# A change to a kernel

A Trainium2 kernel in raw Bass. Each change is traced through the code before it is run; then its result is given, and at the end why.

## The inputs

From the reference program:

~~~python
D_MODEL = 1024
BATCH = 1
SEQ = 2048
DEPTH = 1
GRID_W = 64
CTX_LEN = 256
DN_HEADS = 4
DN_HEAD_DIM = 128
DN_WIDTH = DN_HEADS * DN_HEAD_DIM
DN_CHUNK = 64
DN_CONV_W = 3
HY_WIDTH = 256
HY_BANDS = 16
HY_EMB = 1 + 2 * HY_BANDS
HY_ORDER = 64
HY_CONV_W = 3
HY_TARGET = 1e-2
HY_FAST = 0.3
HY_SLOW = 1.5
SC_WIDTH = 256
SC_CONV_W = 3
N_BRANCH = 3
A_COLS = 4 * DN_WIDTH + 4 * DN_HEADS
B_OFF = A_COLS
C_OFF = B_OFF + 3 * HY_WIDTH
G_OFF = C_OFF + 3 * SC_WIDTH
N_IN = G_OFF + N_BRANCH * D_MODEL
N_EXPERTS = 16
CAPACITY_FACTOR = 2
EXPERT_FF = 768
NORM_EPS = 1e-6
kernel_name = "hybrid_deltanet_hyena_shortconv_ecmoe_diffusion"
~~~

The reference program's inputs, by name, type and shape:

~~~text
x: float32 [1, 2048, 1024]
c: float32 [1, 1024]
ctx: float32 [1, 256, 1024]
c_ctx: float32 [1024]
ada_w: float32 [1, 1024, 6144]
ada_b: float32 [1, 6144]
norm1_g: float32 [1, 1024]
norm2_g: float32 [1, 1024]
w_in: float32 [1, 1024, 6672]
dn_conv_w: float32 [1, 3, 1536]
dn_a_log: float32 [1, 2, 4]
dn_dt_bias: float32 [1, 2, 4]
dn_norm_g: float32 [1, 128]
hy_conv_w: float32 [1, 3, 768]
hy_conv_b: float32 [1, 768]
hy_w1: float32 [1, 33, 64]
hy_b1: float32 [1, 64]
hy_w2: float32 [1, 64, 64]
hy_b2: float32 [1, 64]
hy_w3: float32 [1, 64, 512]
hy_freq: float32 [1, 64]
hy_d_bias: float32 [1, 256]
sc_conv_w: float32 [1, 3, 256]
w_branch_a: float32 [1, 512, 1024]
w_branch_b: float32 [1, 256, 1024]
w_branch_c: float32 [1, 256, 1024]
w_out: float32 [1, 1024, 1024]
router_w: float32 [1, 1024, 16]
exp_w_gate: float32 [1, 16, 1024, 768]
exp_w_up: float32 [1, 16, 1024, 768]
exp_w_down: float32 [1, 16, 768, 1024]
final_norm_g: float32 [1024]
~~~

## The kernel

This version passes the check below. Parts that the changes do not touch are left out, as marked.

~~~python
import math
from contextlib import ExitStack
import numpy as np
import concourse.bass as bass
from concourse import mybir
F32 = mybir.dt.float32
U32 = mybir.dt.uint32
ALU = mybir.AluOpType
ACT = mybir.ActivationFunctionType
AXX = mybir.AxisListType.X
ds = bass.ds
P = 128
D = 1024
KD = D // P
# ... lines 15 to 22 left out
HW = 256
B_OFF = A_COLS
C_OFF = B_OFF + 3 * HW
G_OFF = C_OFF + 3 * HW
# ... lines 27 to 34 left out
NE, CAP, FF = 16, 256, 768
# ... lines 36 to 42 left out
T_SU, T_BLK, T_E0, T_E1, T_DIAG, T_ROW, T_PLACE, T_IOTA, T_IDX, N_RT = 0, 128, 256, 528, 800, 928, 1056, 1072, 1088, 1104
def shape_tables():
    i = np.arange(P)
    r, c = i[:, None], i[None, :]
    ui, li, su, sl = r <= c, r >= c, r < c, r > c
    tri = np.stack([ui, li, su, sl], 1).astype(np.float32)
    pair = (r == (c ^ 1)).astype(np.float32)
    lv = [(r // (2 * b) == c // (2 * b)) & (r // b != c // b) for b in LEVELS]
    lv = np.stack(lv, 1).astype(np.float32)
    n = FN * FN
    k, s, i2, row = i // 4, i // 2 % 2, i % 2, i[:, None]
    angle = lambda f, t: 2 * np.pi * ((f * t) % n) / n
    even = lambda t: np.where(t // FN % 2 == 0, 1.0, -1.0)
    def weights(t):
        t = t[..., None]
        return np.where(s == 0, np.cos(angle(k, t)), np.where(k == 0, even(t), -np.sin(angle(k, t))))
    m, q = np.arange(PAIRS)[None, :], row % FN
    kept = lambda t: np.where(t[..., None] % FN == m[..., None] + PAIRS * i2, weights(t), 0.0)
    fa = np.stack([kept(FR // 2 * row + m % 16), kept(np.where(row < FN, FR * q + m, (n - FR * q - -m % PAIRS) % n))], 1)
    fa = fa.reshape(P, 2, PAIRS // NB, NB, P)[:, :, BLOCKS].transpose(0, 2, 1, 3, 4)
    a2 = np.arange(FN)
    t = FR * a2[None, :] + m.T
    k3, s3 = k[:, None, None], s[:, None, None]
    fd = np.where(s3 == 0, np.cos(angle(k3, t)), np.where(k3 == 0, even(t), -np.sin(angle(k3, t))))
    fd = fd * np.where(k3 == 0, 1.0, 2.0) / n * (a2 % 2 == i2[:, None, None])
    top = lambda x, y: np.concatenate([np.concatenate(x, 1), np.concatenate(y, 1)], 0)
    turned = lambda x: np.concatenate([x[FN:], -x[:FN]], 0)
    n2, k2, j = np.arange(FN)[:, None], np.arange(FN)[None, :], np.arange(FK)[None, :]
    g = np.exp(-1j * angle(FN * n2, k2))
    gr, gi = g.real, g.imag
    inv = top([gr, -gi], [gi, gr])
    e0, e1 = np.exp(-1j * angle(FN * n2, j)), np.exp(-1j * angle(n2, FK + FN * j))
    none, last = np.zeros((FN, FK)), np.where(n2 % 2 == 0, 1.0, -1.0)
    second = lambda x: np.concatenate([last, x[:, 1:]], 1)
    p_z = top([e0.real, none, second(e0.imag), none], [none, e1.real, none, e1.imag])
    p_r = top([e0.real, none, second(e0.real), none], [none, e1.real, none, e1.real])
    p_i = top([e0.imag, none, e0.imag, none], [none, e1.imag, none, e1.imag])
    alone = np.where(row % FN == 0, 0.0, 1.0)
    p_inv = p_z.T * (1 + alone)
    gm = np.stack([top([gr, gi], [-gi, gr]), top([gr, gr], [-gi, -gi]), top([gi, gi], [gr, gr]), inv, turned(inv),
                   p_z, p_r, p_i * alone.T, p_inv, turned(p_inv) * alone], 1)
    pos = np.arange(SEQ, dtype=np.float64)
    t = pos / (SEQ - 1)
    bands = np.linspace(1e-4, 15, 16)
    ang = (2.0 * math.pi / SEQ) * pos[:, None] * bands
    feats = np.concatenate([t[:, None], np.cos(ang), -np.sin(ang)], 1).T
    deltas = np.abs(np.linspace(math.log(1e-2) / 1.5, math.log(1e-2) / 0.3, HW))
    win = np.exp(-t[:, None] * deltas)
    win2 = np.concatenate([win, win], 1)
    win2[0, HW:] = 0.0
    p, t, e = i, np.arange(17)[:, None], np.arange(NE)[None, :]
# ... lines 94 to 100 stand in the diff
            "t_fd": f(fd), "t_feat": f(feats), "t_win": f(win2), "t_rt": f(rt)}
def build(nc, A, out, stop=99):
    scr = lambda name, shape: nc.dram_tensor(name, shape, F32).ap()
    sz_d = scr("sz_d", (16, P, HEADS, P))
    kT_d, qT_d, kN_d, vN_d = [scr(n, (NCH, P, HEADS, P)) for n in ("kT_d", "qT_d", "kN_d", "vN_d")]
    o_d = [scr(n, (NCH, P, HEADS, P)) for n in ("of_d", "ob_d")]
    z_d = scr("z_d", (SEQ, HW))
    h_d = scr("h_d", (SEQ, 2 * HW))
    fa_d = scr("fa_d", (2, FK, 2, FN, HW))
    fb_d = scr("fb_d", (FK, 2, FN, HW))
    mg_d = scr("mg_d", (KD, P, SEQ))
    mod_d = scr("mod_d", (1, 4 * D))
    x1_d, h2_d = scr("x1_d", (SEQ, D)), scr("h2_d", (SEQ, D + NE))
    with ExitStack() as top:
        used = []
        def sem(name):
            used.append(nc.alloc_semaphore(name))
            return used[-1]
# ... lines 119 to 122 left out
        def sbt(stack, name, shape, dt=F32):
            return stack.enter_context(nc.sbuf_tensor(name, shape, dt))
        PS = [top.enter_context(nc.psum_tensor(f"bank{i}", [P, 512], F32)) for i in range(8)]
        settled = top.enter_context(nc.semaphore("settled"))
        def plainly(eng):
            eng.sem_inc(settled, 1)
        eye = sbt(top, "eye", [P, P])
        ones = sbt(top, "ones", [P, P])
        epst = sbt(top, "epst", [P, 1])
        cols = sbt(top, "cols", [P, N_ROWS])
        sh1 = sbt(top, "sh1", [P, KD, 2])
        gain1 = sbt(top, "gain1", [P, KD, 2])
        csil = sbt(top, "csil", [P, 2, KD])
        aff = sbt(top, "aff", [P, SEQ // P, NE])
        PH = top.enter_context(ExitStack())
        hT = sbt(PH, "hT", [P, KD, SEQ])
        gst = top.enter_context(ExitStack())
        hTc = sbt(gst, "hTc", [P, KD, CTX])
# ... lines 141 to 146 stand in the diff
            ada = sbt(st, "ada", [P, 4, KD, 512])
            mrow = sbt(st, "mrow", [2, 2, 512])
            cb, sqj = sbt(st, "cb", [P, 2, D]), sbt(st, "sqj", [P, 2, D])
            ss = sbt(st, "ss", [P, len(groups), 4])
            feat, win = sbt(st, "feat", [66, 2, TW]), sbt(st, "win", [P, 2, 4, TW])
            w1, w2, w3 = sbt(st, "w1", [66, P]), sbt(st, "w2", [P, P]), sbt(st, "w3", [P, 2, 2 * HW])
            arg, turns, hid1, hid2 = [sbt(st, n, [P, TW]) for n in ("arg", "turns", "hid1", "hid2")]
            rows_zero, rows_in, rows_T = sem("rows_zero"), sem("rows_in"), sem("rows_T")
            ada_in, ada_mm, mrow_ok, m_tr, gain_ok = [sem(f"ada_in{b}") for b in range(4)], sem("ada_mm"), sem("mrow_ok"), sem("m_tr"), sem("gain_ok")
            v_chain, cols_ok, sil_e, sil_ok = sem("v_chain_m"), sem("cols_ok"), sem("sil_e"), sem("sil_ok")
            w_zero, mw_in, f_in, win_in, f_st = sem("w_zero"), sem("mw_in"), [sem("f_in0"), sem("f_in1")], [sem("win_in0"), sem("win_in1")], [sem("f_st0"), sem("f_st1")]
            l_mm, l_arg, l_sin, l3_mm, l3_ok, f_ch = sem("l_mm"), sem("l_arg"), sem("l_sin"), sem("l3_mm"), sem("l3_ok"), sem("f_ch")
# ... lines 159 to 163 left out
            squares_to = lambda g: sum(t for t, _, _ in groups[:g + 1])
            def rows_of(g):
                return cb if g == 0 else ada[:, g - 1].rearrange("p (j e) c -> p j (e c)", e=2)
            def junk(j):
                return sqj[:, j % 2, :]
            with nc.Block() as block:
                @block.sync
                def _(sp):
                    sp.dma_start(eye[:, :], A["t_eye"]).then_inc(rows_in, 16)
                    for b in range(4):
                        sp.dma_start(ada[:, b], A["ada_w"][0, :, b * 512:(b + 1) * 512].rearrange("(k p) c -> p k c", p=P)).then_inc(ada_in[b], 16)
                    sp.dma_start(cb[:, :, :], A["ctx"][0].rearrange("(j p) c -> p j c", p=P)).then_inc(x_in[0], 16)
# ... lines 176 to 181 stand in the diff
                    pool.memset(ones[:, :], 1.0).then_inc(rows_zero, 1)
                    pool.memset(epst[:, :], EPS).then_inc(rows_zero, 1)
                    pool.memset(w1[:, :], 0.0).then_inc(w_zero, 1)
                    pool.memset(w2[:, :], 0.0).then_inc(w_zero, 1)
                    pool.memset(w3[:, :, :], 0.0).then_inc(w_zero, 1)
                    def load_feat(p):
                        for v in range(2):
                            c = 2 * p + v
                            pool.dma_start(feat[33 * v:33 * v + 33, p, :], A["t_feat"][:, c * TW:(c + 1) * TW]).then_inc(f_in[p], 16)
                    def load_win(c):
                        pool.dma_start(win[:, c % 2], A["t_win"][c * TW:(c + 1) * TW, :].rearrange("(j p) c -> p j c", p=P)).then_inc(win_in[c % 2], 16)
                    load_feat(0)
# ... lines 194 to 440 left out
        for Q, (tp, hp, kind) in enumerate(quads):
            first.append(len(units))
            units += [(2 * hp + r, kind, 2 * tp + 1 + c) for r, c in ((0, 0), (1, 1), (0, 1), (1, 0))]
            if with_ctx(Q):
                units += [(2 * hp, kind, 0), (2 * hp + 1, kind, 0)]
        NG = len(units)
        first.append(NG)
        quad_of = [Q for Q in range(NQ) for g in range(first[Q], first[Q + 1])]
        ctx_no = {Q: i for i, Q in enumerate(Q for Q in range(NQ) if with_ctx(Q))}
        width = lambda n: CTX if n == 0 else TW
        normed_units = [g for g, u in enumerate(units) if u[1] in (0, 1)]
        turned_units = [g for g, u in enumerate(units) if u[1] in (1, 2)]
        conv_units = [g for g, u in enumerate(units) if u[1] < 3]
        norm_no = {g: q for q, g in enumerate(normed_units)}
        turn_no = {g: r for r, g in enumerate(turned_units)}
# ... lines 456 to 462 stand in the diff
            cb, cx = sbt(st, "cb_d", [P, 3, TW]), sbt(st, "cx", [P, 2, CTX])
            tmp = sbt(st, "tmp", [P, TB, TW])
            sg = sbt(st, "sg", [P, TB, TW])
            yb = sbt(st, "yb", [P, YB, TW])
            s2 = sbt(st, "s2", [P, SB, TW])
            nat = sbt(st, "nat", [P, NTB, TW])
            wg = sbt(st, "wg", [P, KD, 16])
            gl, gT = sbt(st, "gl", [P, NCH, 16]), sbt(st, "gT", [16, 2, TW])
            dtb, alog = sbt(st, "dtb", [P, 8]), sbt(st, "alog", [P, 8])
            gx, ge, gt = [sbt(st, n, [P, NCH, 8]) for n in ("gx", "ge", "gt")]
# ... lines 473 to 479 stand in the diff
            conv1, conv2, conv3 = sem("conv1"), sem("conv2"), sem("conv3")
            clamp_ok, sig1, sig2, sig3 = sem("clamp_ok"), sem("sig1"), sem("sig2"), sem("sig3")
            y_ok, sq_ok, sum_mm, rn1, rn2 = sem("y_ok"), sem("sq_ok"), sem("sum_mm"), sem("rn1"), sem("rn2")
# ... lines 483 to 490 stand in the diff
                Q, i = quad_of[g], g - first[quad_of[g]]
                if i < 3:
                    return cb[:, i, :]
                return X(Q)[:, :] if i == 3 else cx[:, i - 4, :]
            def released(eng, g):
                if units[g][1] < 3:
                    eng.wait_ge(conv3, conv_no[g] + 1)
                else:
                    eng.wait_ge(conv1, g + 1)
            def places(g):
                h, kind, n = units[g]
                if kind == 3:
                    return [(n - 1) * 4]
                return [0, 18] if n == 0 else [2 + (n - 1) * 4]
            def yb_stored(g):
                return 16 * sum(len(places(v)) for v in range(g % YB, g + 1, YB) if units[v][1] != 2)
            def nat_stored(r):
                return 16 * sum(len(places(turned_units[v])) for v in range(r % NTB, r + 1, NTB))
            def in_turn(Q):
                late = list(range(first[Q - 1] + 2, first[Q])) if Q else []
                return (late[0:1], late[1:2], late[2:3], late[3:4]) if len(late) == 4 else (late[0:1], [], late[1:2], [])
            gate_groups = [(0, CTX)] + [(CTX + g * TW, TW) for g in range(NT)]
            with nc.Block() as block:
                @block.sync
                def _(sp):
# ... lines 516 to 522 stand in the diff
                        chunks = w // P
                        if kind in (0, 1):
                            sp.wait_ge(yn_ok, norm_no[g] + 1)
                        if kind == 3:
                            sp.wait_ge(y_ok, g + 1)
                        if kind != 2:
                            dst = (qT_d, kT_d, None, sz_d)[kind]
                            for c in places(g):
                                sp.dma_start(dst[c:c + chunks, :, h, :].rearrange("c p t -> p c t"),
                                             yb[:, g % YB, 0:w].rearrange("p (c t) -> p c t", t=P)).then_inc(yb_st[g % YB], 16)
                        if kind in (1, 2):
                            r = turn_no[g]
                            dst = (None, kN_d, vN_d)[kind]
                            sp.wait_ge(nat_ok, r + 1)
# ... lines 537 to 543 stand in the diff
                    sp.dma_start(tri[:, :, :], A["t_tri"]).then_inc(gw_in, 16)
                    for Q in range(1, RW):
                        load(Q)
                    done = 0
                    for Q in range(NQ):
                        while done < first[Q] - 4:
                            store(done)
                            done += 1
                        if Q + RW < NQ:
                            sp.wait_ge(c21_mm, Q + 1)
                            if with_ctx(Q):
                                sp.wait_ge(cx_mm, ctx_no[Q] + 1)
                            load(Q + RW)
# ... lines 557 to 564 left out
                def _(pe):
# ... lines 566 to 627 left out
                    for Q in range(NQ):
                        p = quads[Q][0]
                        late = in_turn(Q)
                        pe.wait_ge(raw_in[Q % RW], 16 * (Q // RW + 1))
# ... lines 632 to 689 left out
                def _(act):
                    act.preload_act_table_set("natural_log_exp_and_others")
                    def kept(dst, bank, mm, used, ok, Q):
# ... lines 693 to 695 left out
                        act.activation(dst[:, :], bank[:, :], ACT.Copy).then_inc(ok, 1)
# ... lines 697 to 705 left out
                    def gate_exps():
                        act.wait_ge(sums_mm, 1)
                        for i, dst in enumerate((egc, egc, erest, erest, etot, etot)):
                            d = i % 2
                            act.activation(dst[:, :, d * 4:d * 4 + 4], Y[:, i * 80:(i + 1) * 80].rearrange("p (c h) -> p c h", h=4),
# ... lines 711 to 816 left out
                def _(dve):
                    def sum1(Q):
                        dve.wait_ge(raw_in[Q % RW], 16 * (Q // RW + 1))
# ... lines 820 to 954 left out
                            token2(1)
                        behind(late[2])
                        summed(Q, 0, Y, y_mm, p1s, p1s_ok, c11_ok)
                        behind(late[3])
                        summed(Q, 1, X(Q), u3_mm, p5s, p5s_ok, c22_ok)
                        if Q + 1 < NQ:
                            sum3(Q + 1)
                        behind([first[Q]])
                        summed(Q, 2, Z, z_mm, u2s, u2s_ok, c12_ok)
                        if Q + 1 < NQ:
                            sum4(Q + 1)
                        behind([first[Q] + 1])
# ... lines 967 to 972 stand in the diff
        hst = top.enter_context(ExitStack())
        raw_h = far(hst, "raw_h", [P, 2, KD, 2 * P])
        raw_h_in, g_in = sem("raw_h_in"), sem("g_in")
        with ExitStack() as st:
            NL = len(LEVELS)
            lv, pair = sbt(st, "lv", [P, NL, P]), sbt(st, "pair", [P, P])
            big = lambda name, n: sbt(st, name, [P, n, HEADS, P])
            kT, qT, kN, vN, AT = big("kT", 4), big("qT", 4), big("kN", 4), big("vN", 4), big("AT", 4)
            gS, N2, T, TTF = big("gS", 2), big("N2", 2), big("T", 2), big("TTF", 2)
            E, Nc, E1, Tq, TTm = [sbt(st, n, [P, HEADS, P]) for n in ("E", "Nc", "E1", "Tq", "TTm")]
            S, R, V, O = big("S", 2), big("R", 2), big("V", 2), big("O", 4)
            lv_in, ldk, ldv, o_st = sem("lv_in"), [sem(f"ldk{q}") for q in range(4)], [sem(f"ldv{q}") for q in range(4)], [sem(f"o_st{q}") for q in range(4)]
# ... lines 985 to 1017 left out
            with nc.Block() as block:
                @block.sync
                def _(sp):
                    def load(it, e, bufs, ld):
                        for buf, src in bufs:
                            sp.dma_start(buf[:, e % 4, :, :], src[ds(chunk(it, e), 1), :, :, :].rearrange("a p h t -> p (a h) t")).then_inc(ld[e % 4], 16)
                    keys, values = ((kT, kT_d), (qT, qT_d)), ((kN, kN_d), (vN, vN_d))
                    for e in range(4):
                        load(0, e, keys, ldk)
# ... lines 1027 to 1029 left out
                    for e in range(4):
                        load(0, e, values, ldv)
                    for q in range(2):
                        c0 = B_OFF + q * HW
                        sp.dma_start(raw_h[:, q], A["w_in"][0, :, c0:c0 + HW].rearrange("(k p) c -> p k c", p=P)).then_inc(raw_h_in, 16)
                    sp.dma_start(gm[:, :, :], A["t_g"]).then_inc(g_in, 16)
                    def step(it, w, inverse, more):
                        es = (2 * w, 2 * w + 1)
                        if more:
                            for e in es:
                                sp.wait_ge(kS_mm, item(it, e))
                                load(it, e + 4, keys, ldk)
                        for e in es:
# ... lines 1043 to 1045 left out
                            if more:
                                load(it, e + 4, values, ldv)
# ... lines 1048 to 1324 left out
        gst.close()
        recycle()
        yst = top.enter_context(ExitStack())
# ... lines 1328 to 1330 left out
        with ExitStack() as st:
            raw = raw_h
# ... lines 1333 to 1346 left out
            raw_in, z_st = [sem("raw_in0_h"), sem("raw_in1_h")], [sem("z_st0"), sem("z_st1")]
# ... lines 1348 to 1358 left out
            def w(q, r, c):
                return raw[:, q % 2, 4 * c:4 * c + 4, r * P:(r + 1) * P]
# ... lines 1361 to 1388 left out
            with nc.Block() as block:
                @block.sync
                def _(sp):
                    def load_raw(q):
                        c0 = B_OFF + quads[q][1] * HW
                        sp.dma_start(raw[:, q % 2], A["w_in"][0, :, c0:c0 + HW].rearrange("(k p) c -> p k c", p=P)).then_inc(raw_in[q % 2], 16)
# ... lines 1395 to 1424 left out
                def _(pe):
# ... lines 1426 to 1437 left out
                    def mod_sums(q, place):
                        for b in sums_behind.get((q, place), ()):
# ... lines 1440 to 1443 left out
                    for q in range(NQ):
                        p, kind = quads[q]
                        if q >= 2:
                            pe.wait_ge(raw_in[q % 2], 16 * (q // 2))
# ... lines 1448 to 1484 left out
                def _(act):
                    def kept(dst, bank, mm, used, ok, q):
# ... lines 1487 to 1489 left out
                        act.activation(dst[:, :], bank[:, :], ACT.Copy).then_inc(ok, 1)
# ... lines 1491 to 1494 left out
                    def middle(q, i):
# ... lines 1496 to 1508 left out
                        dst = (at(x0T, q, i), at(zT, q, i), tmp[:, i % 2, :])[kind]
                        act.activation(dst, summand(q, i), ACT.Identity, bias=cols[:, R_HYB + kind * 2 + h:R_HYB + kind * 2 + h + 1],
# ... lines 1511 to 1548 left out
                def _(dve):
# ... lines 1550 to 1610 left out
                    def s1(q):
                        if q >= 2:
                            dve.wait_ge(raw_in[q % 2], 16 * (q // 2))
# ... lines 1614 to 1653 left out
                    for q in range(NQ + 1):
# ... lines 1655 to 1683 left out
                        for place in (2, 5, 6):
                            for b in sums_behind.get((q, place), ()):
# ... lines 1686 to 1702 left out
        with ExitStack() as st:
# ... lines 1704 to 1764 left out
        hst.close()
# ... lines 1766 to 1771 left out
        ost = top.enter_context(ExitStack())
# ... lines 1773 to 1775 left out
        with ExitStack() as st:
# ... lines 1777 to 1913 left out
        mst.close()
        wst = top.enter_context(ExitStack())
        raw_w = far(wst, "raw_w", [P, 2, KD, 2 * P])
        raw_in, bw_in = [sem("raw_in0"), sem("raw_in1")], [sem(f"bw_in{j}") for j in range(3)]
        branch_weights = [(0, 4, "w_branch_a"), (4, 2, "w_branch_b"), (6, 2, "w_branch_c")]
        with ExitStack() as st:
# ... lines 1920 to 1931 left out
            with nc.Block() as block:
                @block.sync
                def _(sp):
                    def load(b):
                        if b >= RD:
                            sp.wait_ge(d_mm, (b - RD + 1) * BE)
                        sp.dma_start(bb[:, b % RD], fb_d.rearrange("k r (i m) c -> (k r i) m c", i=2)[:, NB * b:NB * (b + 1), :]).then_inc(d_in[b % RD], 16)
                    load(0)
                    sp.dma_start(fd[:, NB:PAIRS, :], A["t_fd"][:, NB:PAIRS, :]).then_inc(fd_in, 16)
                    for b in range(1, RD):
                        load(b)
                    for b in range(NBLK):
                        if b + RD < NBLK:
                            load(b + RD)
# ... lines 1946 to 1949 left out
                        if b == NBLK - RD:
                            for q in range(2):
                                c0 = G_OFF + q * D
                                sp.dma_start(raw_w[:, q], A["w_in"][0, :, c0:c0 + 2 * P].rearrange("(k p) c -> p k c", p=P)).then_inc(raw_in[q], 16)
# ... lines 1954 to 2019 left out
        ost.close()
        if stop == 11:
            return
        with ExitStack() as st:
            raw = raw_w
# ... lines 2025 to 2041 left out
            def w(q, r, c):
                return raw[:, q % 2, 4 * c:4 * c + 4, r * P:(r + 1) * P]
# ... lines 2044 to 2058 left out
            with nc.Block() as block:
                @block.sync
                def _(sp):
                    for q, (k0, nk, name) in enumerate(branch_weights):
                        sp.dma_start(bw[:, k0:k0 + nk, :], A[name][0, :, 0:2 * P].rearrange("(k p) c -> p k c", p=P)).then_inc(bw_in[q], 16)
                    def load_raw(q):
                        _, cp, j = quads[q]
                        c0 = G_OFF + j * D + cp * 2 * P
                        sp.dma_start(raw[:, q % 2], A["w_in"][0, :, c0:c0 + 2 * P].rearrange("(k p) c -> p k c", p=P)).then_inc(raw_in[q % 2], 16)
# ... lines 2068 to 2097 left out
                def _(pe):
# ... lines 2099 to 2114 left out
                    for q in range(NQ):
                        p, cp, j = quads[q]
                        pe.wait_ge(raw_in[q % 2], 16 * (q // 2 + 1))
# ... lines 2118 to 2153 left out
                def _(act):
                    def kept(dst, bank, mm, ok, q):
                        act.wait_ge(mm, q + 1)
                        act.activation(dst[:, :], bank[:, :], ACT.Copy).then_inc(ok, 1)
# ... lines 2158 to 2178 left out
                def _(dve):
                    def gated(q, i):
                        dve.wait_ge(o_mm, 4 * q + i + 1)
                        dve.wait_ge(sg_ok[i], q + 1)
                        if quads[q][2] == 0:
                            if q >= 3:
                                dve.wait_ge(mg_st[i], 16 * (q // 3))
                            dst = mg[:, i, :]
                        else:
                            dst = sg[:, i, :]
                        dve.tensor_tensor(dst, sg[:, i, :], O(q, i)[:, :], ALU.mult).then_inc(pr_ok[i], 1)
# ... lines 2190 to 2197 left out
                    def s1(q):
                        dve.wait_ge(raw_in[q % 2], 16 * (q // 2 + 1))
# ... lines 2200 to 2294 left out
        wst.close()
# ... lines 2296 to 2298 left out
        far = lambda name, shape: top.enter_context(nc.sbuf_tensor(name, shape, F32, side="right"))
        rt, fgb, g2b = far("rt", [P, N_RT]), far("fgb", [P, D]), far("g2b", [P, D])
        with ExitStack() as st:
            XB, HB, NP = 4, 3, TILES // 2
            modb = sbt(st, "mods", [P, 2, D])
            rw = sbt(st, "rw", [P, KD, NE])
# ... lines 2305 to 2323 left out
            with nc.Block() as block:
                @block.sync
                def _(sp):
# ... lines 2327 to 2336 left out
                    sp.dma_start(rt[:, :], A["t_rt"]).then_inc(rt_in, 16)
# ... lines 2338 to 2357 left out
                def _(pe):
# ... lines 2359 to 2369 left out
                    def route(t):
# ... lines 2371 to 2375 left out
                        for k in range(KD):
                            last = pe.matmul(PS[6][:, 0:NE], h2T[:, t % 2, k, :], rw[:, k, :], start=(k == 0), stop=(k == KD - 1))
# ... lines 2378 to 2426 left out
                def _(dve):
# ... lines 2428 to 2459 left out
                    def softmax(t):
                        q = t % 2
                        dve.wait_ge(lg_mm, t + 1)
                        dve.reduce_max(mx[:, q, :], PS[6][:, 0:NE], axis=AXX).then_inc(mx_ch, 1)
# ... lines 2464 to 2502 left out
                def _(act):
                    act.preload_act_table_set("natural_log_exp_and_others")
                    def kept(dst, bank, mm, used, ok, m):
# ... lines 2506 to 2508 left out
                        act.activation(dst[:, :], bank[:, :], ACT.Copy).then_inc(ok, 1)
                    def exponent(t):
                        q = t % 2
                        act.wait_ge(mx_ch, t * 2 + 2)
                        act.activation(aff[:, t, :], PS[6][:, 0:NE], ACT.Exp, bias=mx[:, q, :], accum_out=sm[:, q, :]).then_inc(ex_ok, 1)
# ... lines 2514 to 2562 left out
                                pool.tensor_tensor(x1[:, q, :], x1[:, q, :], xt[:, 0, :], ALU.add).then_inc(xa_ok, 1)
                            else:
                                pool.tensor_tensor(half(x1[:, q], t, 1), half(x1[:, q], t, 1), half(xt[:, 1], t, 1), ALU.add).then_inc(xa_ok, 1)
                        shifted(2 * m)
                    shifted(TILES - 1)
        if stop == 13:
            return
        recycle()
        yst.close()
        PH.close()
        fst = top.enter_context(ExitStack())
        idxP = sbt(fst, "idxP", [P, 2, NE], U32)
# ... lines 2575 to 2585 stand in the diff
            raw = sbt(st, "raw_e", [P, 4, KD * FF])
            U1, U2, U4 = [sbt(st, n, [P, 4 * HF * P]) for n in ("U1", "U2", "U4")]
            xe, xeT = sbt(st, "xe", [P, 2, 2, D + NE]), sbt(st, "xeT", [P, KD, CAP])
            T1, T2, T4 = [sbt(st, n, [P, 4, P]) for n in ("T1_e", "T2_e", "T4_e")]
            hid = sbt(st, "hid_e", [P, FT, CAP])
            H1, H2, H4 = [sbt(st, n, [P, HF, P]) for n in ("H1", "H2", "H4")]
            sgm, gm = sbt(st, "sgm", [P, 2, HF, P]), sbt(st, "gm_e", [P, 4, HF, P])
            p1s, p5s, u2s = [sbt(st, n, [P, 512]) for n in ("p1s_e", "p5s_e", "u2s_e")]
            ye = sbt(st, "ye", [P, 2, D])
            idc = sbt(st, "idc", [P, 2, 2], U32)
            raw_in = [sem(f"raw_in{b}_e") for b in range(4)]
            p1_mm, p5_mm, u2_mm, y_mm, u3_mm, z_mm, c21_mm = [sem(n + "_e") for n in ("p1_mm", "p5_mm", "u2_mm", "y_mm", "u3_mm", "z_mm", "c21_mm")]
# ... lines 2598 to 2601 left out
            NM = 3 * NE
            LAST = NE - 1
# ... lines 2604 to 2609 left out
            lists_at = raw[:, 3, :]
            hotA = lists_at[:, 0:2048].rearrange("p (t e a) -> p t e a", e=8, a=16)
            hotB = lists_at[:, 2048:4096].rearrange("p (t e b) -> p t e b", e=8, b=16)
            least, slot, chosen = [lists_at[:, 4096 + r * 256:4352 + r * 256].rearrange("p (t e) -> p t e", e=NE) for r in range(3)]
            own, spread = [lists_at[:, 4864 + h * P:4992 + h * P].rearrange("p (e b) -> p e b", b=16) for h in range(2)]
            mask = lists_at[:, 5120:5632].rearrange("p (g t e) -> p g t e", g=2, e=NE)
            digf = lists_at[:, 5632:6144].rearrange("p (g t e) -> p g t e", g=2, e=NE)
            hits, cntB = [ye[:, 0, h * 512:h * 512 + 512].rearrange("p (b t) -> p b t", t=P) for h in range(2)]
            affS, thrB = ye[:, 1, 0:2 * P].rearrange("p (h t) -> p h t", t=P), ye[:, 1, 2 * P:3 * P]
            EARLY = 2
            EP = EARLY * 16
            earlyA, earlyB = [ye[:, 0, h * 512:h * 512 + 512].rearrange("p (t e a) -> p t e a", e=EARLY, a=16) for h in range(2)]
            def tokens(t):
# ... lines 2623 to 2625 left out
                return xs[:, :] if t == 6 else raw[:, slot, at * D:(at + 1) * D]
            X, Y, Z = lambda n: PS[(4, 7)[n % 2]], PS[5], PS[6]
            cols3 = lambda v: v[:, 0:HF * P].rearrange("p (f t) -> p f t", t=P)
            def w(n, r, c):
                return raw[:, n % 4, :].rearrange("p (k f) -> p k f", f=FF)[:, 4 * c:4 * c + 4, r * HF * P:(r + 1) * HF * P]
            def wd(n, r, c):
                return raw[:, n % 4, :].rearrange("p (k c) -> p k c", c=D)[:, r * HF:(r + 1) * HF, c * 512:(c + 1) * 512]
# ... lines 2633 to 2638 left out
            with nc.Block() as block:
                @block.sync
                def _(sp):
                    sp.dma_start(h2_d[:, D:D + NE].rearrange("(t p) e -> p t e", p=P), aff[:, :, :]).then_inc(aff_st, 16)
                    for n in range(NM):
# ... lines 2644 to 2648 left out
                        sp.dma_start(raw[:, n % 4, :].rearrange("p (k c) -> p k c", c=inner),
                                     A[name][0, n // 3, :, :].rearrange("(k p) c -> p k c", p=P)).then_inc(raw_in[n % 4], 16)
# ... lines 2651 to 2668 left out
                        load_tokens(t)
                    for t in range(4, TILES):
                        store_tokens(t)
                    sp.wait_ge(n_st, 16 * TILES)
                @block.vector
                def _(dve):
                    n = [0]
                    def link(ins):
                        n[0] += 1
                        ins.then_inc(d_ch, 1)
                        dve.wait_ge(d_ch, n[0])
                    def threshold():
# ... lines 2681 to 2700 stand in the diff
                        dve.tensor_copy(thrB[:, :], thr.to_broadcast([P, P])).then_inc(thrB_ok, 1)
                        for g, op in enumerate((ALU.is_gt, ALU.is_equal)):
                            for h in range(2):
                                dve.tensor_scalar(hits[:, 2 * g + h, :], affS[:, h, :], thr, 0.0, op, ALU.add, accum_out=cnt[:, 2 * g + h:2 * g + h + 1]).then_inc(cnt_ok, 1)
                        dve.wait_ge(cnt_ok, 4)
                        dve.tensor_copy(cntB[:, :, :], cnt[:, :].unsqueeze(2).to_broadcast([P, 4, P])).then_inc(cntB_ok, 1)
                        dve.wait_ge(thr_tr, 1)
                        limit = PS[2][:, 0:NE].unsqueeze(1).to_broadcast([P, TILES, NE])
                        for g, op in enumerate((ALU.is_gt, ALU.is_equal)):
                            dve.tensor_tensor(mask[:, g], aff[:, :, :], limit, op).then_inc(mask_ok, 1)
                        dve.wait_ge(pos_mm, 1)
                        link(dve.tensor_scalar(need[:, :], PS[3][:, TILES * NE:17 * NE], -1.0, float(CAP), ALU.mult, ALU.add))
                        dve.wait_ge(pos_mm, 2)
                    def digits(a, b):
                        of = lambda v: v[:, :, a:b]
                        tiles = lambda v: v[:, 0:TILES * NE].rearrange("p (t e) -> p t e", e=NE)
# ... lines 2717 to 2724 left out
                        link(dve.scalar_tensor_tensor(slot_e, chosen_e, -2.0 * CAP, slot_e, ALU.mult, ALU.add))
                        link(dve.tensor_scalar(slotu_e, slot_e, 2.0 * CAP, None, ALU.add))
# ... lines 2727 to 2730 left out
                    def early_one_hot():
                        shape = [P, TILES, EARLY, 16]
                        high, low = [digf[:, h, :, 0:EARLY].unsqueeze(3).to_broadcast(shape) for h in range(2)]
                        iota = rt[:, T_IOTA:T_IOTA + 16].unsqueeze(1).unsqueeze(1).to_broadcast(shape)
                        index = rt[:, T_IDX:T_IDX + TILES].unsqueeze(2).unsqueeze(3).to_broadcast(shape)
                        dve.tensor_tensor(earlyA, high, iota, ALU.is_equal).then_inc(hot_ok, 1)
                        dve.tensor_tensor(earlyB, low, iota, ALU.is_equal).then_inc(hot_ok, 1)
                        dve.wait_ge(hot_ok, 1)
                        dve.tensor_tensor(earlyA, earlyA, index, ALU.mult).then_inc(hot_ok, 1)
                    def one_hot(g):
                        if g == 1:
                            dve.wait_ge(list_mm, 2)
                        high, low = digf[:, 0, :, g * 8:(g + 1) * 8], digf[:, 1, :, g * 8:(g + 1) * 8]
                        index = rt[:, T_IDX:T_IDX + TILES].unsqueeze(2).to_broadcast([P, TILES, 8])
                        for a in range(16):
                            dve.scalar_tensor_tensor(hotA[:, :, :, a], high, float(a), index, ALU.is_equal, ALU.mult).then_inc(hot_ok, 1)
                        for b in range(16):
                            dve.tensor_scalar(hotB[:, :, :, b], low, float(b), None, ALU.is_equal).then_inc(hot_ok, 1)
                    def compacted(i):
# ... lines 2750 to 2754 left out
                        own_e = rt[0:n, T_DIAG:T_DIAG + n].rearrange("p (e b) -> p e b", b=16)
                        row = rt[0:n, T_ROW:T_ROW + P].rearrange("p (r b) -> p r b", b=16)
# ... lines 2757 to 2772 left out
                    digits(EARLY, NE)
# ... lines 2774 to 2777 left out
                    def sum1(n):
                        dve.wait_ge(raw_in[n % 4], 16 * (n // 4 + 1))
# ... lines 2780 to 2804 left out
                    def summed(n, dst, bank, mm, other, other_ok, ok):
                        dve.wait_ge(mm, n + 1)
                        dve.wait_ge(other_ok, n + 1)
                        if n % 3 == 2:
                            dve.tensor_tensor(dst, bank[:, :], other[:, :], ALU.add).then_inc(ok, 1)
                        else:
                            dve.tensor_tensor(dst, cols3(bank), cols3(other), ALU.add).then_inc(ok, 1)
# ... lines 2812 to 2925 left out
                    for e in range(NE):
# ... lines 2927 to 2934 left out
                def _(act):
# ... lines 2936 to 2941 left out
                    def kept(n, dst, bank, mm, used, ok):
# ... lines 2943 to 2945 left out
                        if n % 3 == 2:
                            act.activation(dst[:, :], bank[:, :], ACT.Copy).then_inc(ok, 1)
                        else:
                            act.activation(dst[:, 0:HF * P], bank[:, 0:HF * P], ACT.Copy).then_inc(ok, 1)
# ... lines 2950 to 3010 left out
                        sigmoid(e, 0, gm[:, 0], c11_ok)
                        sigmoid(e, 1, gm[:, 2], c22_ok)
                        sigmoid(e, 2, gm[:, 1], c12_ok)
                        sigmoid(e, 3, cols3(X(3 * e)), c21_mm)
                        sums_kept(3 * e + 1)
                        to_sbuf(e + 1)
                        sums_kept(3 * e + 2)
                    last_expert()
                @block.tensor
                def _(pe):
                    def threshold():
# ... lines 3022 to 3030 stand in the diff
                        pe.wait_ge(cntB_ok, 1)
                        for g in range(2):
                            for h in range(2):
                                pe.matmul(PS[3 + g][:, 0:17 * NE], cntB[:, 2 * g + h, :], rt[:, (T_E0, T_E1)[h]:(T_E0, T_E1)[h] + 17 * NE], start=(h == 0), stop=False)
                        for g in range(2):
                            pe.wait_ge(mask_ok, g + 1)
                            pe.matmul(PS[3 + g][:, 0:TILES * NE], rt[:, T_SU:T_SU + P], mask[:, g].rearrange("p t e -> p (t e)"), start=False, stop=True).then_inc(pos_mm, 1)
                    def early_list():
                        pe.wait_ge(hot_ok, 3)
                        for t in range(TILES):
                            last = pe.matmul(PS[5][0:EP, 0:EP], earlyA[:, t].rearrange("p e a -> p (e a)"), earlyB[:, t].rearrange("p e b -> p (e b)"),
                                             start=(t == 0), stop=(t == TILES - 1))
                        last.then_inc(list_mm, 1)
                        pe.wait_ge(spread_ok, 1)
                        pe.matmul(PS[6][:, 0:16], spread[0:EP, :, :].rearrange("p r b -> p (r b)"), rt[0:EP, T_PLACE:T_PLACE + 16], start=True, stop=True).then_inc(idx_mm, 1)
# ... lines 3046 to 3053 left out
                    def indices(g):
# ... lines 3055 to 3057 left out
                        pe.matmul(PS[1][:, 0:16], spread[:, :, :].rearrange("p r b -> p (r b)"), rt[:, T_PLACE:T_PLACE + 16], start=True, stop=True).then_inc(idx_mm, 1)
# ... lines 3059 to 3089 left out
                    def gate_or_up(n):
                        e = n // 3
                        pe.wait_ge(raw_in[n % 4], 16 * (n // 4 + 1))
# ... lines 3093 to 3122 left out
                    def down(n):
                        e = n // 3
                        pe.wait_ge(raw_in[n % 4], 16 * (n // 4 + 1))
# ... lines 3126 to 3150 left out
                    def last_down():
                        n = 3 * LAST + 2
                        pe.wait_ge(raw_in[n % 4], 16 * (n // 4 + 1))
# ... lines 3154 to 3167 left out
                    for e in range(NE):
# ... lines 3169 to 3172 left out
                        if e + 1 < NE:
# ... lines 3174 to 3178 left out
                def _(pool):
                    def gather(e):
                        b = e % 2
                        pool.tensor_copy(idc[:, b, :], idxP[:, :, e:e + 1].rearrange("p j a -> p (j a)")).then_inc(id_ok, 1)
                        pool.wait_ge(id_ok, e + 1)
                        plainly(pool)
                        for j in range(2):
                            pool.indirect_dma_start(xe[:, b, j, :], None, h2_d, bass.IndirectOffsetOnAxis(idc[:, b, j:j + 1], 0)).then_inc(xe_in[b], 16)
                    def token_sums(e):
                        pool.wait_ge(xe_cp, 4 * e + 4)
                        plainly(pool)
                        pool.tensor_tensor(T1[:, :, :], t(0, 1), t(0, 0), ALU.subtract).then_inc(t_ok, 1)
                        pool.wait_ge(t_ok, 4 * e + 1)
                        pool.tensor_tensor(T2[:, :, :], t(1, 1), T1[:, :, :], ALU.subtract).then_inc(t_ok, 1)
                        pool.tensor_tensor(t(0, 1), t(1, 1), t(0, 1), ALU.subtract).then_inc(t_ok, 1)
# ... lines 3194 to 3199 stand in the diff
                    pool.wait_ge(first_ok, 1)
                    pool.tensor_tensor(us(0, U2), us(0, U1), w(0, 0, 0), ALU.subtract).then_inc(first_ok, 1)
                    pool.tensor_tensor(w(0, 1, 0), w(0, 0, 0), w(0, 1, 0), ALU.subtract).then_inc(first_ok, 1)
                    pool.wait_ge(first_ok, 2)
                    pool.tensor_tensor(us(0, U4), w(0, 0, 1), us(0, U2), ALU.subtract).then_inc(first_ok, 1)
                    pool.wait_ge(slots_ok, 1)
                    pool.wait_ge(aff_st, 16)
                    gather(0)
                    gather(1)
                    token_sums(0)
                    for e in range(LAST):
# ... lines 3211 to 3217 left out
                        if e + 2 < NE:
# ... lines 3219 to 3230 left out
_INS = ["x", "c", "ctx", "c_ctx", "ada_w", "ada_b", "norm1_g", "norm2_g", "w_in", "dn_conv_w", "dn_a_log", "dn_dt_bias",
# ... lines 3232 to 3234 left out
def kernel(**inputs):
# ... lines 3236 to 3238 left out
    given = {n: np.ascontiguousarray(inputs[n]) for n in _INS}
    given.update(shape_tables())
    A = {n: nc.dram_tensor(f"in_{n}", a.shape, F32, kind="ExternalInput").ap() for n, a in given.items()}
# ... lines 3242 to 3245 left out
~~~

## The check

Each version is built for the chip and then run in the instruction-level simulator with its race detector on. The run must end, and the outputs must be finite and agree with the reference within bounds. A version can fail by a data race, a semaphore race, a deadlock, NaN or inf, wrong values, a read of memory that it has not written, or a refusal by the build. The simulator fills memory that was never written with NaN and refuses most reads of bytes that still belong to an earlier tile.

## Change 1, to the kernel above

~~~diff
--- before.py
+++ after.py
@@ -94,7 +94,7 @@
     earlier = lambda half: ((p[:, None, None] % NE == e) & (p[:, None, None] // NE + 8 * half < t)).reshape(P, 17 * NE)
     j8, e8 = np.arange(2)[:, None], np.arange(8)[None, :]
     place = ((p[:, None, None] // 16 == e8) & (p[:, None, None] % 16 // 8 == j8)).reshape(P, 16)
-    rt = np.concatenate([su, r % NE == c % NE, earlier(0), earlier(1), r // 16 == c // 16, r % 8 == c // 16, place,
+    rt = np.concatenate([su, 8.0 * (r % NE == c % NE), earlier(0), earlier(1), r // 16 == c // 16, r % 8 == c // 16, place,
                          np.broadcast_to(np.arange(16), (P, 16)), np.arange(16)[None, :] * P + p[:, None]], 1)
     f = lambda x: np.ascontiguousarray(x, dtype=np.float32)
     return {"t_tri": f(tri), "t_lv": f(lv), "t_pair": f(pair), "t_eye": f(np.eye(P)), "t_fa": f(fa), "t_g": f(gm),
@@ -141,6 +141,9 @@
         def h_of(k, off, n):
             return hTc[:, k, off:off + n] if off < CTX else hT[:, k, off - CTX:off - CTX + n]
         groups = [(2, 0, 1)] + [(4, CTX + g * TW, 0) for g in range(NT)]
+        dst = top.enter_context(ExitStack())
+        raw_d0 = dst.enter_context(nc.sbuf_tensor("raw_d0", [P, KD, 2 * P], F32, side="right"))
+        raw_in0 = sem("raw_in0_d")
         with ExitStack() as st:
             rows = sbt(st, "rows", [P, P])
             small = sbt(st, "small", [P, 16])
@@ -176,6 +179,7 @@
                     for g in range(1, 5):
                         sp.wait_ge(ada_mm, g)
                         sp.dma_start(rows_of(g), A["x"][0, (g - 1) * TW:g * TW, :].rearrange("(j p) c -> p j c", p=P)).then_inc(x_in[g], 16)
+                    sp.dma_start(raw_d0[:, :, :], A["w_in"][0, :, 0:2 * P].rearrange("(k p) c -> p k c", p=P)).then_inc(raw_in0, 16)
                 @block.gpsimd
                 def _(pool):
                     pool.memset(rows[:, :], 0.0).then_inc(rows_zero, 1)
@@ -456,7 +460,7 @@
         conv_no = {g: c for c, g in enumerate(conv_units)}
         with ExitStack() as st:
             TB, YB, SB, NTB, RW = 3, 7, 4, 3, 3
-            raw = sbt(st, "raw_d", [P, RW, KD, 2 * P])
+            raw = sbt(st, "raw_d", [P, RW - 1, KD, 2 * P])
             S1, S2, S3, S4 = [sbt(st, n, [P, 4, P]) for n in ("S1_d", "S2_d", "S3_d", "S4_d")]
             T1, T2, T3, T4 = [sbt(st, n, [P, 4, TW]) for n in ("T1_d", "T2_d", "T3_d", "T4_d")]
             p1s, p5s, u2s = [sbt(st, n, [P, TW]) for n in ("p1s_d", "p5s_d", "u2s_d")]
@@ -473,7 +477,7 @@
             wg_in, gw_in, rows_mm, rows_cp, gates_tr = sem("wg_in"), sem("gw_in"), sem("rows_mm"), sem("rows_cp"), sem("gates_tr")
             gd, ga, sums_mm, sums_ok = sem("gd"), sem("ga"), sem("sums_mm"), sem("sums_ok")
             GD_DONE, CHAIN_AT, SUMS_AT = 22, 1, 2
-            raw_in = [sem(f"raw_in{k}_d") for k in range(RW)]
+            raw_in = [raw_in0] + [sem(f"raw_in{k}_d") for k in range(1, RW)]
             p1_mm, p5_mm, u2_mm, y_mm, u3_mm, z_mm, c21_mm, cx_mm = [sem(n + "_d") for n in ("p1_mm", "p5_mm", "u2_mm", "y_mm", "u3_mm", "z_mm", "c21_mm", "cx_mm")]
             s1_ok, s2_ok, s3_ok, s4_ok, t1_ok, t2_ok, t3_ok, t4_ok = [sem(n + "_d") for n in ("s1_ok", "s2_ok", "s3_ok", "s4_ok", "t1_ok", "t2_ok", "t3_ok", "t4_ok")]
             p1s_ok, p5s_ok, u2s_ok, c11_ok, c22_ok, c12_ok, cx_ok = [sem(n + "_d") for n in ("p1s_ok", "p5s_ok", "u2s_ok", "c11_ok", "c22_ok", "c12_ok", "cx_ok")]
@@ -483,8 +487,10 @@
             yn_ok, tr_mm, nat_ok = sem("yn_ok"), sem("tr_mm"), sem("nat_ok")
             yb_st, nat_st = [sem(f"yb_st{b}") for b in range(YB)], [sem(f"nat_st{b}") for b in range(NTB)]
             X, Y, Z = lambda Q: PS[Q % 2], PS[2], PS[3]
+            def weights(Q):
+                return raw_d0 if Q % RW == 0 else raw[:, Q % RW - 1]
             def w(Q, r, c):
-                return raw[:, Q % RW, 4 * c:4 * c + 4, r * P:(r + 1) * P]
+                return weights(Q)[:, 4 * c:4 * c + 4, r * P:(r + 1) * P]
             def t(p, r, c):
                 return hT[:, 4 * r:4 * r + 4, (2 * p + c) * TW:(2 * p + c + 1) * TW]
             def source(g):
@@ -516,7 +522,7 @@
                     def load(Q):
                         tp, hp, kind = quads[Q]
                         c0 = kind * DNW + hp * 2 * P
-                        sp.dma_start(raw[:, Q % RW], A["w_in"][0, :, c0:c0 + 2 * P].rearrange("(k p) c -> p k c", p=P)).then_inc(raw_in[Q % RW], 16)
+                        sp.dma_start(weights(Q)[:, :, :], A["w_in"][0, :, c0:c0 + 2 * P].rearrange("(k p) c -> p k c", p=P)).then_inc(raw_in[Q % RW], 16)
                     def store(g):
                         h, kind, n = units[g]
                         w = width(n)
@@ -537,7 +543,6 @@
                             for c in places(g):
                                 sp.dma_start(dst[c:c + chunks, :, h, :].rearrange("c p t -> p c t"),
                                              nat[:, r % NTB, 0:w].rearrange("p (c t) -> p c t", t=P)).then_inc(nat_st[r % NTB], 16)
-                    load(0)
                     sp.dma_start(wg[:, :, :], A["w_in"][0, :, 4 * DNW:A_COLS].rearrange("(k p) c -> p k c", p=P)).then_inc(wg_in, 16)
                     sp.dma_start(dtb[:, :], A["dn_dt_bias"].rearrange("a d h -> a (d h)").to_broadcast([P, 8])).then_inc(gw_in, 16)
                     sp.dma_start(alog[:, :], A["dn_a_log"].rearrange("a d h -> a (d h)").to_broadcast([P, 8])).then_inc(gw_in, 16)
@@ -967,6 +972,7 @@
                     behind(range(first[NQ - 1] + 2, NG + 4))
         if stop == 4:
             return
+        dst.close()
         far = lambda stack, name, shape: stack.enter_context(nc.sbuf_tensor(name, shape, F32, side="right"))
         mst = top.enter_context(ExitStack())
         gm = far(mst, "gm", [P, 10, P])
@@ -2575,11 +2581,12 @@
         with ExitStack() as st:
             BITS = 30
             votes = sbt(st, "votes", [P, 1])
-            cand, up, full = sbt(st, "cand", [P, 3, 1], U32), sbt(st, "up", [P, 1], U32), sbt(st, "full", [P, 1], U32)
+            cand, up, low = sbt(st, "cand", [P, 3, 1], U32), sbt(st, "up", [P, 1], U32), sbt(st, "low", [P, 1], U32)
+            wanted_votes = sbt(st, "wanted_votes", [P, 1])
             cnt = sbt(st, "cnt", [P, 4])
             need, zsum = sbt(st, "need", [P, NE]), sbt(st, "zsum", [P, 16])
             slotu, digu = sbt(st, "slotu", [P, TILES, NE], U32), sbt(st, "digu", [P, 2, TILES, NE], U32)
-            affS_tr, affS_ok, c0_ok, voted, vote_mm, full_ok, pair_ok, cand_ok = sem("affS_tr"), sem("affS_ok"), sem("c0_ok"), sem("voted"), sem("vote_mm"), sem("full_ok"), sem("pair_ok"), sem("cand_ok")
+            affS_tr, affS_ok, c0_ok, voted, vote_mm, pair_ok, cand_ok = sem("affS_tr"), sem("affS_ok"), sem("c0_ok"), sem("voted"), sem("vote_mm"), sem("pair_ok"), sem("cand_ok")
             thrB_ok, thr_tr, cnt_ok, cntB_ok, mask_ok, pos_mm, d_ch = sem("thrB_ok"), sem("thr_tr"), sem("cnt_ok"), sem("cntB_ok"), sem("mask_ok"), sem("pos_mm"), sem("d_ch")
             hot_ok, list_mm, z_ch, spread_ok, idx_mm, slots_ok, aff_st = sem("hot_ok"), sem("list_mm"), sem("z_ch"), sem("spread_ok"), sem("idx_mm"), sem("slots_ok"), sem("aff_st")
             HF = FT // 2
@@ -2681,20 +2688,18 @@
                         dve.wait_ge(affS_tr, 1)
                         dve.tensor_copy(affS[:, :, :].rearrange("p h t -> p (h t)"), PS[0][:, 0:2 * P]).then_inc(affS_ok, 1)
                         dve.wait_ge(affS_ok, 1)
-                        dve.wait_ge(c0_ok, 1)
+                        dve.wait_ge(c0_ok, 2)
                         for i in range(BITS):
                             bit = 1 << (BITS - 1 - i)
                             c, nxt = cand[:, i % 3, :], cand[:, (i + 1) % 3, :]
                             if i >= 1:
                                 dve.wait_ge(cand_ok, i)
                             dve.tensor_scalar(hits[:, 0:2, :], affS[:, :, :], c.bitcast(F32), 0.0, ALU.is_ge, ALU.add, accum_out=votes[:, :]).then_inc(voted, 1)
-                            dve.tensor_scalar(nxt, c, bit | bit >> 1, None, ALU.bitwise_xor).then_inc(pair_ok, 1)
+                            dve.tensor_scalar(low[:, :], c, bit | bit >> 1, None, ALU.bitwise_xor).then_inc(pair_ok, 1)
                             dve.tensor_scalar(up[:, :], c, bit >> 1, None, ALU.bitwise_or).then_inc(pair_ok, 1)
                             dve.wait_ge(vote_mm, i + 1)
-                            dve.tensor_scalar(full[:, :], PS[1][:, 0:1], CAP - 0.5, None, ALU.is_ge).then_inc(full_ok, 1)
-                            dve.wait_ge(full_ok, i + 1)
                             dve.wait_ge(pair_ok, 2 * i + 2)
-                            dve.copy_predicated(nxt, full[:, :], up[:, :]).then_inc(cand_ok, 1)
+                            dve.tensor_scalar(nxt.bitcast(F32), PS[1][:, i % 2:i % 2 + 1], low[:, :].bitcast(F32), up[:, :].bitcast(F32), ALU.max, ALU.min).then_inc(cand_ok, 1)
                         dve.wait_ge(cand_ok, BITS)
                     def slots():
                         thr = cand[:, BITS % 3, :].bitcast(F32)
@@ -3022,9 +3027,12 @@
                         for h in range(2):
                             last = pe.transpose(PS[0][:, h * P:(h + 1) * P], aff[:, h * 8:(h + 1) * 8, :].rearrange("p t e -> p (t e)"), eye[:, :])
                         last.then_inc(affS_tr, 1)
+                        pe.wait_ge(c0_ok, 2)
                         for i in range(BITS):
+                            margin = PS[1][:, i % 2:i % 2 + 1]
+                            pe.matmul(margin, rt[:, T_BLK:T_BLK + P], wanted_votes[:, :], start=True, stop=False)
                             pe.wait_ge(voted, i + 1)
-                            pe.matmul(PS[1][:, 0:1], rt[:, T_BLK:T_BLK + P], votes[:, :], start=True, stop=True).then_inc(vote_mm, 1)
+                            pe.matmul(margin, rt[:, T_BLK:T_BLK + P], votes[:, :], start=False, stop=True).then_inc(vote_mm, 1)
                     def slots():
                         pe.wait_ge(thrB_ok, 1)
                         pe.transpose(PS[2][:, 0:P], thrB[:, :], eye[:, :]).then_inc(thr_tr, 1)
@@ -3194,6 +3202,7 @@
                         pool.wait_ge(t_ok, 4 * e + 2)
                         pool.tensor_tensor(T4[:, :, :], t(1, 0), T2[:, :, :], ALU.subtract).then_inc(t_ok, 1)
                     pool.memset(cand[:, 0, :].bitcast(F32), 2.0 ** -63).then_inc(c0_ok, 1)
+                    pool.memset(wanted_votes[:, :], (0.5 - CAP) / 8).then_inc(c0_ok, 1)
                     pool.wait_ge(raw_in[0], 16)
                     plainly(pool)
                     pool.tensor_tensor(us(0, U1), w(0, 1, 0), w(0, 1, 1), ALU.add).then_inc(first_ok, 1)
~~~

### Trace

1. The diff, hunk by hunk.
 - `rt`: the 128 columns at `T_BLK` become 8.0 instead of 1.0.
 - New stack `dst` holding `raw_d0` [P,8,256] on the right side, and semaphore `raw_in0`.
 - SP in the modulation block loads `raw_d0` and increments `raw_in0` by 16.
 - `raw_d` shrinks from 3 slots to 2; `raw_in[0]` becomes `raw_in0`; `weights(Q)` picks the buffer; `w` and `load` use it; `load(0)` goes; `dst.close()` follows the block.
 - Expert stage: `full` and `full_ok` go, `low` and `wanted_votes` come.
 - DVE `threshold`: `c0_ok` waited to 2, `low` replaces the early write of `nxt`, and one max/min `tensor_scalar` from PS[1] replaces the compare and the predicated copy.
 - PE `threshold`: two matmuls per trip into PS[1] column i%2, the first before the `voted` wait.
 - Pool: a second memset, incrementing `c0_ok`.

2. Values of the margin. `wanted_votes` is (0.5-256)/8 = -31.9375, exact in binary. The block matrix has 8.0 for the 8 partitions of one expert, so the first matmul gives 8*8*(-31.9375) = -2044. The second adds 8*count. The sum is 8*(count-255.5): at least 4 for count 256, at most -4 for 255. The only printed use of `T_BLK` is in these two matmuls, so the scaling reaches nothing else that is shown.

3. Does max/min select the right word? Trip 0: c is 2^-63, bits 0x20000000, bit = 1<<29. `low` = c ^ 0x30000000 = 0x10000000 (2^-95) and `up` = 0x30000000 (2^-31). Every candidate stays at or below 0x3FFFFFFF, just under 2.0. With margin >= 4, max gives the margin and min gives `up`; with margin <= -4, max gives `low`, and `low` <= `up`. Middle trip 15: bit is 1<<14, `low` clears it and sets 1<<13, `up` keeps both. Trip 29: bit>>1 is 0, `low` = c^1, `up` = c. While the top bit is kept, all words are normal floats, and a softmax score ranked 256 of 2048 lies far above 2^-63. The arithmetic closes.

4. Operand legality. One tensor input comes from PSUM, the two pointer scalars are both F32, and the output is F32 in SBUF. The Trainium skill's Vector page requires two [P,1] scalars to share a dtype, which they do. The bitwise operations on U32 are unchanged apart from the destination. Legal.

5. DVE ordering on `low`, `up` and `nxt`. The page warns that same-engine read-after-write needs a semaphore; `dve.wait_ge(pair_ok, 2 * i + 2)` stands before the read of `low` and `up`. Their rewriting in trip i+1 comes after `dve.wait_ge(cand_ok, i)` with the next i, so the former read is finished. `nxt` cycles over three slots; the votes and the two bitwise operations that read the slot last were finished by `vote_mm` and `pair_ok`. The final wait on `BITS` stays. `full_ok` leaves its allocation, increment and wait together in the printed lines.

6. `c0_ok`: two Pool increments, and both DVE and PE wait for 2, so either order of completion satisfies the wait only when both memsets have landed. PE reads `wanted_votes` after `pe.wait_ge(c0_ok, 2)`. The first reading of `rt` moves ahead of `voted`; `rt` was loaded in the earlier block under `rt_in`, whose wait lies in unprinted lines. Nothing printed makes this a fault.

7. PS[1] over the trips. PE order is: start matmul col 0; wait `voted` 1; stop matmul col 0, `vote_mm` = 1; start matmul col 1; wait `voted` 2; and so on. DVE order is: votes 0; `low`; `up`; wait `vote_mm` 1; read PS[1] col 0, `cand_ok` = 1; wait `cand_ok` 1; votes 1, `voted` = 2.
 Question: what holds the start matmul of trip 1 behind the DVE read of trip 0? The matmul sits before `pe.wait_ge(voted, 2)`, and the wait passed before it, `voted` >= 1, is met by votes 0, which precede the read. So nothing orders the two. At trip 0 the bank is quiet, since DVE reads it only later.

8. Do the alternating columns close that? They keep the bytes apart: col 1 written, col 0 read. They also protect reuse, since col 0 is rewritten in trip 2 after `voted` 2, which follows the trip 0 read. But both columns lie in bank PS[1] and the output and the read cover all 128 partitions. The skill's PSUM page says a TensorE write and a VectorE read in one bank and quadrant at once raise PSUM_COLLISION even at disjoint columns, and that guarding is by bank rather than address. The old matmul waited for `voted` i+1, which is behind the read of trip i-1, so it had that order; the new first matmul does not.

9. How likely is overlap? `vote_mm` = 1 releases the DVE read at the same point where PE, without a wait, goes on to the start matmul for col 1. The two start nearly together. A middle trip, i = 15, repeats this: the start on col 1 against the DVE read of col 0 from trip 14. The last case is the start of trip 29 against the read of trip 28; trip 29's own read has no matmul behind it in this loop. That is 29 unordered pairs.

10. Accumulation bits. `start=True` in trip 1 clears the whole bank's bits, yet col 0's group was already stopped, and its data stays. The second matmul finds col 1's bits set and adds. No two groups are open together. The sums are sound.

11. `raw_d0` hand-over. The load adds 16 to `raw_in0` in the modulation block; PE and DVE wait for 16*(0//3+1) = 16 in the next block. `load(3)` comes after `c21_mm` >= 1 and makes 32, needed at Q=3. Q%3 = 1 and 2 map to slots 0 and 1, so every printed use is in range. Unprinted direct uses of `raw` and any `recycle()` in lines 194 to 440 cannot be checked.

12. Space. Modulation stage per partition: top tiles at most 2756, `hT` and `hTc` 73728, stage tiles 120464, together 196948; plus 8192 gives 205140 against about 212,800, so about 7,700 remain. The projection stage trades 8192 for 8192. `dst.close()` precedes the later right-side tiles, and the nested functions' own `dst` names are local.

13. Weighing. Arithmetic, operands, weight prefetch and semaphore counts hold on the printed lines. The one finding is the unordered TensorE write and VectorE read in bank PS[1], present from trip 1 on. The forecast is a PSUM bank conflict reported as a data race; the doubt is whether the detector compares banks or only bytes.

Verdict before the run: it fails with a data race (chance of passing: 30 in 100).

### Result

The version failed with a data race.

~~~text
PsumBankConflict: PSUM bank conflict (core 0): DVE READ(bank1) and the earlier PE WRITE(bank1) both use PSUM bank 1, partitions 0-31, and nothing orders them: the earlier instruction is PE instruction #5767 and engine DVE is only synchronized with PE instructions through #5766.
Prior Instruction I-18175 :  PE Matmult out=[dt.float32@bank1_set+1:[[512, 128], [1, 1]]] in=[dt.float32@wanted_votes_set:[[1, 128], [1, 1]], dt.float32@rt_set+128:[[1104, 128], [1, 128]]] start_tensor_calc=True stop_tensor_calc=False tile_size=(128, 128) tile_position=(0, 0) 
Current Instruction I-15308 : DVE TensorScalarPtr wait:S[pair_ok]>=2 out=[dt.float32@cand_set+1:[[3, 128], [1, 1]]] in=[dt.float32@bank1_set:[[512, 128], [1, 1]], dt.float32@low_set:[[1, 128], [1, 1]], dt.float32@up_set:[[1, 128], [1, 1]]] op0=AluOpType.max reverse0=False op1=AluOpType.min reverse1=False apply_transpose=False is_tensor_scalar_addr=False is_scalar_tensor_tensor=False is_tensor_tensor_scan=False negate_second_output=False  update:S[cand_ok]++1
~~~

## Trying a fix

Steps 7 and 8 found it: PE instruction #5767 is the trip 1 start matmul on bank1 column 1, and the DVE max/min of trip 0 reads bank1 column 0. PE must wait for `cand_ok`, which that read increments; this keeps the matmul ahead of the votes.

~~~diff
--- before.py
+++ after.py
@@ -3030,4 +3030,6 @@
                         pe.wait_ge(c0_ok, 2)
                         for i in range(BITS):
+                            if i >= 1:
+                                pe.wait_ge(cand_ok, i)
                             margin = PS[1][:, i % 2:i % 2 + 1]
                             pe.matmul(margin, rt[:, T_BLK:T_BLK + P], wanted_votes[:, :], start=True, stop=False)
~~~

The read of trip i-1 makes `cand_ok` equal i, so every start matmul from trip 1 on follows it. That read needs only `vote_mm` = i, already issued, so no deadlock arises. The next `cand_ok` increment needs `vote_mm` = i+1, behind the PE wait, so no semaphore race. Earlier stages have evidently run; the remaining risk is wrong values from the max/min selection or unprinted lines, and it looks small. Chance of passing: 90 in 100.

The patched version passed the check.

The run confirms that the added `cand_ok` order removes the conflict; the patched version was not run on a chip. The patch cures the fault, giving up only the opening matmul's overlap with the previous trip's read. "PE must wait" is too strong: separate banks for neighbouring trips could also do. "That read needs only `vote_mm` = i" omits `pair_ok` >= 2*i, from DVE's own earlier instructions. "This keeps the matmul ahead of the votes" claims too much: the opening matmul of trip i stands ahead of PE's wait for `voted` i+1, but `cand_ok` i releases it and the votes of trip i alike, so the two may run side by side. No hunk was tested alone.

## Why change 1 failed

By the Trainium skill's PSUM page, order is owed per bank and quadrant. Before the change, the only matmul of a trip stood behind `voted` i+1, and those votes followed the earlier PSUM read through `full_ok` and `cand_ok`. On a chip the result could be wrong too (not run): overlapping accesses raise `PSUM_COLLISION`, and colliding reads mostly return wrong data.

The trace in hindsight. The forecast was right, and steps 7 and 8 decided it. Step 9's 29 pairs recount correctly: reads of trips 0 to 28 against openings of trips 1 to 29.

The result settles step 13's doubt: between two engines' accesses to PSUM, the detector compares banks and quadrants, not only bytes.

Steps 6 (`rt_in`), 11 (`recycle()`, other uses of `raw`) and 12 (the size of `cols`, and `TW`) lean on left-out lines. The patched version, which keeps those lines, passed the check.

To carry over. When a matmul is hoisted above the wait that held it, check which read or write by another engine in the same PSUM bank and quadrant that wait used to order. By the PSUM page, separate columns there give no protection, while separate banks or separate quadrants do.
